# A change to a kernel

A Trainium2 kernel in raw Bass. Each change is traced through the code before it is run; then its result is given, and at the end why.

## The inputs

From the reference program:

~~~python
D_MODEL = 1024
BATCH = 1
SEQ = 256
DEPTH = 2
GRID_W = 64
CTX_LEN = 256
N_MIXERS = 2
N_ATTN_LAYERS = (DEPTH + N_MIXERS - 1) // N_MIXERS
N_RET_LAYERS = DEPTH // N_MIXERS
HEAD_DIM = 64
N_HEADS = D_MODEL // HEAD_DIM
N_KV_HEADS = N_HEADS // 4
GQA_GROUP = N_HEADS // N_KV_HEADS
WINDOW = 128
ATTN_BLOCK = 128
ATTN_PROJ = (N_HEADS + 2 * N_KV_HEADS) * HEAD_DIM
RET_HEADS = D_MODEL // 256
RET_QK_DIM = D_MODEL // RET_HEADS
RET_V_DIM = 2 * D_MODEL // RET_HEADS
RET_VWIDTH = 2 * D_MODEL
RET_CHUNK = 128
RET_PROJ = 2 * D_MODEL + 2 * RET_VWIDTH
D_FF = -(-8 * D_MODEL // (3 * 256)) * 256
ROPE_BASE = 10000.0
EPS = 1e-6
NEG_INF = -1e30
CHUNK = 64
WIN_CHUNKS = WINDOW // CHUNK
BAND = (WIN_CHUNKS + 1) * CHUNK
ATTN_WIDTH = D_MODEL // 2
N_Q_HEADS = ATTN_WIDTH // HEAD_DIM
N_KV_HEADS_2 = N_Q_HEADS // 4
KV_WIDTH = N_KV_HEADS_2 * HEAD_DIM
LRU_WIDTH = D_MODEL
LRU_BLOCKS = 16
LRU_BLOCK = LRU_WIDTH // LRU_BLOCKS
CONV_WIDTH = 4
LRU_C = 8.0
N_MEM = 256
def setup_inputs(seed=0):
    out = dict(first_inputs(seed))
    for name, value in second_inputs(seed + 1).items():
        if name != "x":
            out[name + "_2"] = value
    return out
def setup_inputs(seed=0):
    import zlib
    import numpy as np
    out = dict(_drawn_inputs(seed))
    spreads = {}
    factors = {'norm1_g': 6.348,
     'norm2_g': 5.336,
     'attn_q_norm': 8.0,
     'attn_k_norm': 8.0,
     'attn_sink': 8.0,
     'ret_gn_g': 8.0,
     'gate_bias_2': 3.754,
     'attn_sinks_2': 200.0,
     'lru_ba_2': 64.0,
     'lru_bx_2': 200.0,
     'mem_norm_2': 8.0,
     'ffn1_norm_2': 8.0,
     'w_attn_out_2': 12.498,
     'conv_w_2': 7.709,
     'conv_b_2': 64.0,
     'lru_wa_2': 8.0,
     'lru_wx_2': 24.435,
     'lru_lambda_2': 8.0,
     'ffn2_norm_2': 8.0,
     'w_lru_out_2': 2.852}
    for name, (base, spread) in spreads.items():
        noise = np.random.default_rng([zlib.crc32(name.encode()), seed]).standard_normal(out[name].shape)
        drawn = base * np.exp(spread * noise) if base else spread * noise
        out[name] = jnp.asarray(drawn.astype(out[name].dtype))
    for name, factor in factors.items():
        out[name] = (out[name] * factor).astype(out[name].dtype)
    return out
~~~

## The kernel

This version passes the check below. Parts that the changes do not touch are left out, as marked.

~~~python
from contextlib import ExitStack
import numpy as np
import concourse.bass as bass
from concourse import mybir
F32 = mybir.dt.float32
F32R = mybir.dt.float32r
ALU = mybir.AluOpType
ACT = mybir.ActivationFunctionType
P = 128
D = 1024
DC = D // P
S = 256
FF = 2816
FC = FF // P
COLS = 256
KCH = 4
SLOTS = 4
LAG = 3
# ... lines 19 to 21 left out
RH, RQ, RV = 4, 256, 512
# ... lines 23 to 27 left out
def shape_constants():
    tok = np.arange(S)
# ... lines 30 to 65 left out
class Job:
    def __init__(self, unit_chunks, ends, iters, acts_from=0):
        self.unit_chunks = unit_chunks
        self.ends = ends
        self.iters = iters
        self.body = len(unit_chunks)
# ... lines 72 to 74 left out
    def unit(self, l, it, p):
        return self.unit0 + p + it * self.body + (l * self.unit_step if self.unit_step else 0)
# ... lines 77 to 80 left out
    def done(self, l=None):
        return self.taken(l, self.iters - 1, self.per - 1)
# ... lines 83 to 133 left out
        name, it, p = side_unit(k)
# ... lines 135 to 155 left out
def build(nc, a, out, const_at):
    J = JOBS
    st = ExitStack()
    with st:
        def sb(name, shape, dt=F32, on=st):
            return on.enter_context(nc.sbuf_tensor(name, shape, dt))
        def sem(name):
            return st.enter_context(nc.semaphore(name))
        raw = sb("raw", [P, SLOTS, KCH, COLS])
        w_hi = sb("w_hi", [P, SLOTS, KCH, COLS], F32R)
        w_lo = sb("w_lo", [P, SLOTS, KCH, COLS], F32R)
        xT = sb("xT", [P, DC, 2 * S])
        h_hi = sb("h_hi", [P, DC, 2 * S], F32R)
        h_lo = sb("h_lo", [P, DC, 2 * S], F32R)
# ... lines 170 to 201 left out
        def arena(*parts):
            with ExitStack() as on:
                return [sb(n, s, d, on) for n, s, d in parts]
# ... lines 205 to 213 left out
        probs = arena(("p_skip", [P, 10 * 2 * S + 4 * 256 + 4 * 2 * S + 8 * S], F32), ("probs", [P, 4, 2 * S], F32))[1]
        r_q, r_k, r_v, r_g, cos_r, sin_r, swp, rot, r_d, r_p = arena(
            ("r_q", [P, DC, S], F32), ("r_k", [P, DC, 2 * S], F32), ("r_v", [P, 4, 2 * D], F32), ("r_g", [P, 16, S], F32),
            ("cos_r", [P, 2, S], F32), ("sin_r", [P, 2, S], F32), ("swp", [P, 2, S], F32), ("rot", [P, 2, S], F32),
            ("r_d", [P, 4, S], F32), ("r_p", [P, 4, S], F32))
        r_d2 = arena(("d_skip", [P, 72 * S], F32), ("r_d2", [P, 4, S], F32))[1]
        r_ds = [r_d, r_d2]
        r_y = arena(("r_skip", [P, 72 * S + 4 * S], F32), ("r_y", [P, 2, 2 * S], F32))[1]
        (gates, gy, XR, XC, R, GI, k_d, v_2, km, vm, probs2, probs_t2, bias2) = arena(
            ("gates", [P, 24, S], F32), ("gy", [P, DC, S], F32), ("XR", [P, DC, S + 4], F32), ("XC", [P, DC, S], F32),
# ... lines 224 to 229 stand in the diff
        q_2 = rows[:, 0:D].rearrange("p (c t) -> p c t", c=4)
        cq_2 = rows[:, D:2 * D].rearrange("p (c t) -> p c t", c=4)
        window = act_buf
        sq_of = act_buf[:].rearrange("p a (c t) -> p a c t", c=2)
        v_T = std
        nf_m = rows[:, 0:2 * D].rearrange("p (c t) -> p c t", t=S)
        z_hi = h_hi[:].rearrange("p c (u t) -> p (c u) t", u=2)
        z_lo = h_lo[:].rearrange("p c (u t) -> p (c u) t", u=2)
        acc = st.enter_context(nc.psum_tensor("acc", [P, 2, 2, 512], F32))
        wk = st.enter_context(nc.psum_tensor("wk", [P, 4, 512], F32))
        sc_ps = [wk[:, 0], wk[:, 1]]
        pt_ps = [wk[:, 2], acc[:, 0, 1]]
        o_ps = [wk[:, 3], acc[:, 1, 1]]
        ro_ps = [[wk[:, 2], wk[:, 3]], [acc[:, 1, 0], acc[:, 1, 1]]]
        ry_ps = [[acc[:, 0, 0], acc[:, 0, 1]]] * (RH - 1) + [[wk[:, 0], wk[:, 1]]]
        load = [sem(f"load{k}") for k in range(SLOTS)]
        hi_done = sem("hi_done")
        lo_done = sem("lo_done")
        units_used = sem("units_used")
        acc_free = sem("acc_free")
        x_done = sem("x_done")
        in_x, in_c, in_m = sem("in_x"), sem("in_c"), sem("in_m")
        in_prm0, in_prm, in_ones, in_const = sem("in_prm0"), sem("in_prm"), sem("in_ones"), sem("in_const")
        in_attn, in_tabs, in_rope = sem("in_attn"), sem("in_tabs"), sem("in_rope")
        setup = sem("setup")
        prm_t, prm_ok = sem("prm_t"), sem("prm_ok")
        turned = sem("turned")
        c_ok, c_hi_ok, c_lo_ok = sem("c_ok"), sem("c_hi_ok"), sem("c_lo_ok")
        soft_a, soft_v = sem("soft_a"), sem("soft_v")
        ada_sum, mod_ok, gain_ok = sem("ada_sum"), sem("mod_ok"), sem("gain_ok")
        sq_ok = sem("sq_ok")
        sqb_ok = sem("sqb_ok")
        ss_ok = sem("ss_ok")
        std_ok, rstd_ok = sem("std_ok"), sem("rstd_ok")
        nf_ok, nh_ok, h_ok = sem("nf_ok"), sem("nh_ok"), sem("h_ok")
        hsq, hss, hstd, hrec, hback, hn, hperm, hrot, hqk, kd_ok = [sem(k) for k in (
            "hsq", "hss", "hstd", "hrec", "hback", "hn", "hperm", "hrot", "hqk", "kd_ok")]
        s_ok, m_raw, m_ok, p_ok, den_ok, rec_ok, pn_ok, t_ok, pt_ok = [sem(k) for k in (
            "s_ok", "m_raw", "m_ok", "p_ok", "den_ok", "rec_ok", "pn_ok", "t_ok", "pt_ok")]
        o_ok, o_hi_ok, o_done = sem("o_ok"), sem("o_hi_ok"), sem("o_done")
        hid_hi_ok, hid_ok = sem("hid_hi_ok"), sem("hid_ok")
        swp_ok, rot_ok, rope_ok = sem("swp_ok"), sem("rot_ok"), sem("rope_ok")
        dx_in, dx_e, dc_e, d_ok, rs_ok, rp_ok, ro_ok = [sem(k) for k in ("dx_in", "dx_e", "dc_e", "d_ok", "rs_ok", "rp_ok", "ro_ok")]
        dx_a, bn_ok, mv_ok, gs_ok, gr_ok, y_ok, yt_ok, z_ok, zh_ok, z_done = [sem(k) for k in (
            "dx_a", "bn_ok", "mv_ok", "gs_ok", "gr_ok", "y_ok", "yt_ok", "z_ok", "zh_ok", "z_done")]
        cur_ok, conv_ok, xch_ok, xc_ok, zero_ok = [sem(k) for k in ("cur_ok", "conv_ok", "xch_ok", "xc_ok", "zero_ok")]
        e2_ok, cl_ok, mu_ok, gx_ok, b_ok, scan_ok, lru_ok, lruh_ok, lru_done = [sem(k) for k in (
# ... lines 277 to 283 stand in the diff
            return a["shape_constants"][:, o:o + n]
        def chunks(w, k0, nk):
            return w[k0 * P:(k0 + nk) * P, :].rearrange("(k p) n -> p k n", p=P)
        def groups_first():
            gs = []
            for h in range(HEADS):
                for ctx in range(2):
                    half = slice(64 * (h % 2), 64 * (h % 2) + 64)
                    keys = slice(S, 2 * S) if ctx else slice(0, 2 * S)
                    tiles = range(2, 4) if ctx else range(4)
                    gs.append(dict(
# ... lines 295 to 300 left out
                        hi=h_hi[:, h // 2, :], lo=h_lo[:, h // 2, :]))
            return gs
        def groups_window():
            gs = []
            for h in range(WH):
                half = slice(64 * (h % 2), 64 * (h % 2) + 64)
                gs.append(dict(
                    q=[q_2[half, h // 2, r * P:(r + 1) * P] for r in range(2)], k=k_d[half, h // 4, :], nk=S,
                    mask=[bias2[:, h % 2, r * S:(r + 1) * S] for r in range(2)], bias=True, sink=sink_l[:, h:h + 1],
                    scale=HD ** -0.5, v=[v_2[:, t, 64 * (h // 4):64 * (h // 4) + 64] for t in range(2)],
                    out=o_ps[h // 2 % 2][half, 0:S], pair=h // 2, last=h % 2, probs=probs2, probs_t=probs_t2,
                    acc=o_ps[h // 2 % 2][:, 0:S], hi=h_hi[:, h // 2, 0:S], lo=h_lo[:, h // 2, 0:S]))
            return gs
        def groups_memory():
            gs = []
            for h in range(MH):
                gs.append(dict(
                    q=[cq_2[:, h, r * P:(r + 1) * P] for r in range(2)], k=km[:, h, :], nk=S, mask=[nomask[:, :]] * 2,
                    sink=None, scale=P ** -0.5, v=[vm[:, t, P * h:P * h + P] for t in range(2)],
                    out=o_ps[h % 2][:, 0:S], pair=PAIRS_WIN + h, last=True, probs=probs2, probs_t=probs_t2, acc=o_ps[h % 2][:, 0:S],
                    hi=h_hi[:, 4 + h, 0:S], lo=h_lo[:, 4 + h, 0:S]))
            return gs
        def normed_in(n, half):
            return nf if not half else nf_c if isinstance(n, int) else nf_m
        def norm_sums(n, half):
            return wk[:, 2 if half else 3, 0:S]
        def attn_base(which, l):
            if which == "first":
                return 0, 0
            return ITEMS0 + l * (ITEMS_WIN + ITEMS_MEM), PAIRS0 + l * (PAIRS_WIN + PAIRS_MEM)
        T_LAG, N_LAG, O_LAG, H_LAG, L_LAG = 3, 2, 5, 7, 8
        def attn_steps(groups):
# ... lines 333 to 338 stand in the diff
            def stream(name, src, l=None):
                job = J[name]
                def one(it):
                    for p in range(job.body):
                        sp.wait_ge(lo_done, job.unit(l, it, p) + 1)
                        s = src(l, it, p)
                        slot = raw[:, p % SLOTS]
                        dst = slot[:, 0:s.shape[1], :] if s.shape[2] == COLS else \
                            slot[:, 0:2, :].rearrange("p k n -> p (k n)").rearrange("p (c j) -> p c j", j=64)
                        sp.dma_start(dst, s).then_inc(load[p % SLOTS], 16)
                if job.iters == 1:
# ... lines 350 to 395 left out
            with sp.Fori(0, LAYERS2) as l:
# ... lines 397 to 407 left out
                def kvlru(l, it, p):
# ... lines 409 to 420 left out
            for r in range(2):
                sp.wait_ge(fin_ok, 2 * (r + 1))
                sp.dma_start(out[0, r * P:(r + 1) * P, :], rows[:, r * D:(r + 1) * D]).then_inc(stored, 16)
            sp.wait_ge(stored, 32)
        @block.gpsimd
        def _(pool):
            def tokens(dst, src, s):
                for r in range(2):
                    pool.dma_start(dst[:, r * D:(r + 1) * D], src[0, r * P:(r + 1) * P, :]).then_inc(s, 16)
# ... lines 430 to 458 left out
            for n, name in enumerate(("ahead", "behind", "since")):
                pool.dma_start(rows[:, n * 512:(n + 1) * 512], const(name)).then_inc(in_tabs, 16)
            pool.wait_ge(acc_free, J["dn0"].done())
            for name, t in (("cos_r", cos_r), ("sin_r", sin_r)):
                pool.dma_start(t[:].rearrange("p c t -> p (c t)"), const(name)).then_inc(in_rope, 16)
# ... lines 464 to 469 stand in the diff
                for h in range(WH):
                    if h == 2:
                        pool.wait_ge(scan_ok, 8 + l * 8)
                        pool.tensor_tensor(XC[:], XR[:, :, 0:S], gy[:], ALU.mult).then_inc(lru_ok, 1)
                        pool.wait_ge(lruh_ok, 1 + l)
                        pool.tensor_tensor(h_lo[:, :, S:2 * S], XC[:], h_hi[:, :, S:2 * S], ALU.subtract).then_inc(lru_done, 1)
# ... lines 476 to 478 left out
                    pool.tensor_tensor(bias2[:, h % 2, :], alibi[:, :], slopes[:, h:h + 1].broadcast_to((P, 2 * S)), ALU.mult)\
                        .then_inc(bias_ok, 1)
        @block.tensor
        def _(pe):
            def unit_ready(job, l, it, p):
                pe.wait_ge(lo_done, job.unit(l, it, p) + SLOTS + 1)
            def slot_free(job, l, it, b):
                pe.wait_ge(acc_free, job.block(l, it, b) + 1)
            def product(name, l=None, hi=h_hi, lo=h_lo, tok=slice(0, S), rows_of=None, needs=None, normed=None, squared=False):
                job = J[name]
                per = job.body // job.per
                def one(it):
                    for p in range(job.body):
# ... lines 492 to 494 left out
                        if needs:
                            pe.wait_ge(*needs(u, b))
# ... lines 497 to 499 left out
                        if tokens_major:
                            for n, r in enumerate(tokens_major):
                                packed = len(tokens_major) > 2
                                o = acc[:, b % 2, n // 2, (n % 2) * S:(n % 2) * S + S] if packed else acc[:, b % 2, n, 0:S]
                                for k in range(nk):
                                    x = slice(r * P, (r + 1) * P)
                                    kk = u * KCH + k
                                    for i, (xs, ws) in enumerate(((hi, w_hi), (hi, w_lo), (lo, w_hi))):
                                        mm = pe.matmul(o, xs[:, kk, x], ws[:, s, k, :],
                                                       start=(u == 0 and k == 0 and i == 0 and not (packed and n % 2)),
                                                       stop=(last and k == nk - 1 and i == 2), skip_group_check=packed)
                        else:
                            t = tok if not callable(tok) else tok(b)
                            for cb in range(2):
                                o = acc[:, b % 2, cb, 0:t.stop - t.start]
                                for k in range(nk):
# ... lines 516 to 519 left out
                                    for i, (ws, xs) in enumerate(((w_hi, hi), (w_hi, lo), (w_lo, hi))):
                                        mm = pe.matmul(o, ws[:, s, k, c], xs[:, kk, t],
# ... lines 522 to 535 left out
            def modulation_unit(name, it, p):
# ... lines 537 to 541 left out
                for k in range(KCH):
                    for i, ws in enumerate((w_hi, w_lo)):
                        mm = pe.matmul(acc[0:4, b % 2, 0, 0:S], c_parts[:, u * KCH + k, :], ws[:, p % SLOTS, k, :],
# ... lines 545 to 551 left out
            def sum_squares(name, l, n):
                blocks = J[name].iters * J[name].per
                pe.wait_ge(sqb_ok, squared_before(name, l) + n + 1)
                for c in range(2):
                    mm = pe.matmul(wk[:, 3, 0:S], ones[:, :], sq_of[:, n % 2, c, :], start=(n == 0 and c == 0),
# ... lines 557 to 559 left out
            def norm(n, half, l=None):
                pe.wait_ge(sq_ok, n + 1 if l is None else 7 + l)
                src, dst = normed_in(n, half), norm_sums(n, half)
                for c in range(DC):
                    mm = pe.matmul(dst, ones[:, :], src[:, c, :], start=(c == 0), stop=(c == DC - 1))
                mm.then_inc(ss_ok, 1)
            def turn_in(src, s, banks):
                pe.wait_ge(s, 32)
                for g in range(4):
# ... lines 569 to 572 left out
                    dst = banks[g].rearrange("p (c t) -> p c t", c=2)
                    for c in range(2):
                        for r in range(2):
                            f = r * D + (2 * g + c) * P
                            mm = pe.transpose(dst[:, c, r * P:(r + 1) * P], src[:, f:f + P], ident[:, :])
                    mm.then_inc(turned, 1)
            def attention(which, groups, l=None, beside=None, turns={}):
                first, pair0 = attn_base(which, l)
                again = which != "first"
                items = [(g, r) for g in range(len(groups)) for r in range(2)]
                for i in attn_steps(groups):
                    if i < len(items):
                        g, r = items[i]
                        G = groups[g]
                        if i >= 2 or again:
                            pe.wait_ge(m_raw, first + i - 1)
                        pe.matmul(sc_ps[i % 2][:, 0:G["nk"]], G["q"][r], G["k"], start=True, stop=True).then_inc(s_ok, 1)
                    j = i - T_LAG
                    if 0 <= j < len(items):
                        g, r = items[j]
                        G = groups[g]
                        pe.wait_ge(pn_ok, first + j + 1)
                        if j >= 2 or again:
                            pe.wait_ge(pt_ok, first + j - 1)
                        for t in range(G["nk"] // P):
                            mm = pe.transpose(pt_ps[j % 2][:, t * P:(t + 1) * P], G["probs"][:, j % 4, t * P:(t + 1) * P], ident[:, :])
                        for n, (name, c) in enumerate(turns.get(j, [])):
                            mm = turn_chunk(name, c, pt_ps[j % 2][:, S + 2 * n:S + 2 * n + 2])
                        mm.then_inc(t_ok, 1)
                    g = group_at(i, O_LAG, groups)
                    if g is not None:
                        G = groups[g]
                        tiles = G["nk"] // P
                        pe.wait_ge(pt_ok, first + 2 * g + 2)
                        if G["pair"] >= 2 or again:
                            pe.wait_ge(o_done, pair0 + G["pair"] - 1)
                        for t in range(tiles):
                            mm = pe.matmul(G["out"], G["v"][t], G["probs_t"][:, g % 2, t, :], start=(t == 0),
                                           stop=(t == tiles - 1), skip_group_check=True)
                        mm.then_inc(o_ok, 1)
                    if beside:
                        beside(i)
# ... lines 615 to 619 left out
            def turn_parameters(dst, tiles):
                for t in tiles:
                    n = (P, CUR, CUR, PRM3)[t]
                    mm = pe.transpose(dst[:, t * P:t * P + n], prm_rows[0:n, t, :], ident[0:n, 0:n])
# ... lines 624 to 637 left out
            for c in range(16):
                mm = turn_chunk("ada0a", c, wk[:, 0, 2 * c:2 * c + 2])
# ... lines 640 to 679 left out
            def scores(h):
                pe.wait_ge(rope_ok, 8)
                for kt in range(4):
                    if h and kt % 2 == 0:
                        pe.wait_ge(rp_ok, 2 * (h - 1) + kt // 2 + 1)
                    for d in range(2):
                        mm = pe.matmul(wk[:, kt // 2, (kt % 2) * S:(kt % 2) * S + S], r_k[:, 2 * h + d, kt * P:(kt + 1) * P],
# ... lines 687 to 689 left out
            def values(h):
                pe.wait_ge(acc_free, J["rv"].done())
                pe.wait_ge(rp_ok, 2 * h + 2)
                if h == 1:
                    pe.wait_ge(acc_free, J["rg"].done())
                for r in range(2):
                    if h >= 2:
                        pe.wait_ge(y_ok, 2 * (h - 2) + r + 1)
                    for kt in range(4):
                        mm = pe.matmul(ro_ps[h % 2][r], r_p[:, kt, r * P:(r + 1) * P], r_v[:, kt, RV * h:RV * (h + 1)],
                                       start=(kt == 0), stop=(kt == 3))
                    mm.then_inc(ro_ok, 1)
            def turn_y(h):
                if h:
                    pe.wait_ge(z_ok, h)
                else:
                    pe.wait_ge(acc_free, J["rg"].done())
                for r in range(2):
                    pe.wait_ge(y_ok, 2 * h + r + 1)
                    for c in range(4):
                        o = ry_ps[h][c // 2][:, (c % 2) * S + r * P:(c % 2) * S + (r + 1) * P]
                        mm = pe.transpose(o, r_y[:, r, c * P:(c + 1) * P], ident[:, :])
                mm.then_inc(yt_ok, 1)
# ... lines 713 to 723 left out
            mem = slice(S, 2 * S)
            with pe.Fori(0, LAYERS2) as l:
# ... lines 726 to 732 left out
                product("yr", l)
                product("q", l)
                job = J["kvlru"]
                slot_free(job, l, 0, 0)
                slot_free(job, l, 0, 1)
                for p in range(2):
                    unit_ready(job, l, 0, p)
                    for cb in range(2):
                        for k in range(KCH):
                            for i, (ws, xs) in enumerate(((w_hi, h_hi), (w_hi, h_lo), (w_lo, h_hi))):
                                mm = pe.matmul(acc[:, cb, 0, 0:S], ws[:, p, k, cb * P:(cb + 1) * P], xs[:, p * KCH + k, 0:S],
                                               start=(p == 0 and k == 0 and i == 0), stop=(p == 1 and k == KCH - 1 and i == 2))
                    mm.then_inc(units_used, 1)
# ... lines 746 to 752 stand in the diff
                            slot_free(job, l, 0, b)
                        o = acc[:, b % 2, (c % 4) // 2, (c % 2) * S:(c % 2) * S + S]
                        for i, (w, x) in enumerate(((wh, h_hi), (wh, h_lo), (wl, h_hi))):
# ... lines 756 to 769 stand in the diff
                product("w_out", l, tok=mem, needs=lambda u, b: (mg_done, 2 * u + 2 + l * 4), squared=True)
                product("gub", l, normed=8 * (NORMS1 + 3) + l * 32)
                product("dnb", l, hi=hid_hi, lo=hid_lo, needs=lambda u, b: (hid_ok, 33 + min(2 * u + 2, 11) + l * 22), squared=True)
            pe.wait_ge(nf_ok, 8 * (NORM_LAST + 1))
            for r in range(2):
                for c in range(DC):
                    g = 2 * r + c // 4
                    mm = pe.transpose(wk[:, g, (c % 4) * P:(c % 4 + 1) * P] if g < 3 else acc[:, 0, 0, (c % 4) * P:(c % 4 + 1) * P],
                                      nf[:, c, r * P:(r + 1) * P], ident[:, :])
                    if c % 4 == 3:
                        mm.then_inc(fin_t, 1)
        @block.scalar
        def _(act):
            def split(job, l, it, p):
                s, nk = p % SLOTS, job.unit_chunks[p]
                act.wait_ge(load[s], job.loaded(l, it, p))
                act.wait_ge(units_used, job.unit(l, it, p) + 1)
# ... lines 787 to 795 stand in the diff
                act.wait_ge(units_used, job.unit(l, it, job.ends[b]) + SLOTS + 1)
            def ending(job, e):
                return [b for b in range(job.per) if job.ends[b] == e]
            def step(name, evac, l, it, p):
                job = J[name]
                if name == "kvlru" and p >= 2:
                    split_diag(job, l, p)
                else:
                    split(job, l, it, p)
            def evacuate(name, evac, l, it, e):
                for b in ending(J[name], e):
                    if evac:
                        block_done(J[name], l, it, b)
                        evac(l, it, b)
            def head(name, l=None, prev=None, prev_evac=None):
                for p in range(LAG):
                    step(name, None, l, 0, p)
                    if prev:
                        evacuate(prev, prev_evac, l, J[prev].iters - 1, J[prev].body + p - LAG)
            def rest(name, evac, l=None, table=None, between=()):
                job = J[name]
                if table:
                    act.preload_act_table(table)
                for p in range(LAG, job.body):
                    step(name, evac, l, 0, p)
                    evacuate(name, evac, l, 0, p - LAG)
                def one(it):
                    for p in range(job.body):
                        step(name, evac, l, it, p)
                        if p < LAG:
                            evacuate(name, evac, l, it - 1, job.body + p - LAG)
                        else:
                            evacuate(name, evac, l, it, p - LAG)
                for n, other in enumerate(between):
                    if n:
                        one(n)
                    other()
                start = max(len(between), 1)
                if job.iters > start:
                    with act.Fori(start, job.iters) as it:
                        one(it)
# ... lines 837 to 869 left out
            def attention(which, groups, l=None, beside=None, turns={}):
                first, pair0 = attn_base(which, l)
                again = which != "first"
                group0 = first // 2 if which == "first" else ITEMS0 // 2 + l * ((ITEMS_WIN + ITEMS_MEM) // 2)
                items = [(g, r) for g in range(len(groups)) for r in range(2)]
                for i in attn_steps(groups):
                    if beside:
                        beside(i)
                    if i < len(items):
                        g, r = items[i]
                        G = groups[g]
                        act.wait_ge(m_ok, first + i + 1)
                        pr = G["probs"][:, i % 4, 0:G["nk"]]
                        act.activation(pr, pr, ACT.Exp, bias=snm[:, i % 8:i % 8 + 1], accum_out=ssum[:, i % 8:i % 8 + 1])\
                            .then_inc(p_ok, 1)
                        if G["sink"] is not None:
                            act.activation(ses[:, i % 8:i % 8 + 1], G["sink"], ACT.Exp, bias=snm[:, i % 8:i % 8 + 1]).then_inc(p_ok, 1)
                        else:
                            act.activation(ses[:, i % 8:i % 8 + 1], nomask[:, 0:1], ACT.Copy).then_inc(p_ok, 1)
                    j = i - T_LAG
                    if 0 <= j < len(items):
                        g, r = items[j]
                        G = groups[g]
                        tiles = G["nk"] // P
                        act.wait_ge(t_ok, first + j + 1)
                        if g >= 2 or again:
                            act.wait_ge(o_ok, group0 + g - 1)
                        for n, (name, c) in enumerate(turns.get(j, [])):
                            act.copy(mod[:, SIDE.index(name), c, :], pt_ps[j % 2][:, S + 2 * n:S + 2 * n + 2])
                        act.copy(G["probs_t"][:, g % 2, 0:tiles, r * P:(r + 1) * P],
                                 pt_ps[j % 2][:, 0:tiles * P].rearrange("p (t q) -> p t q", q=P)).then_inc(pt_ok, 1)
                    g = group_at(i, H_LAG, groups)
                    if g is not None and groups[g]["last"]:
                        act.wait_ge(o_ok, group0 + g + 1)
                        act.copy(groups[g]["hi"], groups[g]["acc"]).then_inc(o_hi_ok, 1)
# ... lines 905 to 977 left out
            def kvlru(l, it, b):
# ... lines 979 to 985 left out
                else:
                    dst, bias = (R, BA) if b < 4 else (GI, BX)
# ... lines 988 to 1091 left out
            with act.Fori(0, LAYERS2) as l:
# ... lines 1093 to 1111 left out
                act.copy(h_hi[:, :, S:2 * S], XC[:]).then_inc(xch_ok, 1)
# ... lines 1113 to 1115 left out
                head("gates", l, "kvlru", kvlru)
# ... lines 1117 to 1124 left out
                    act.activation(XR[:, :, 0:S], XR[:, :, 0:S], ACT.Sqrt, scale=-1.0, bias=ones[:, 0:1]).then_inc(mu_ok, 1)
                rest("gates", gates_e, l, ACT.Sigmoid, [a_squared, a_itself, multiplier])
                head("cq", l, "gates", gates_e)
                act.wait_ge(lru_ok, 1 + l)
# ... lines 1129 to 1137 stand in the diff
                head("w_out", l, "mem_out", mem_out)
                rest("w_out", squared("w_out"), l)
                act.preload_act_table(ACT.Sqrt)
                head("gub", l, "w_out", squared("w_out"))
# ... lines 1142 to 1150 left out
        def _(dve):
            def split(job, l, it, p):
                s, nk = p % SLOTS, job.unit_chunks[p]
# ... lines 1154 to 1166 stand in the diff
                dve.wait_ge(units_used, job.unit(l, it, job.ends[b]) + SLOTS + 1)
            def ending(job, e):
                return [b for b in range(job.per) if job.ends[b] == e]
            def step(name, l, it, p):
                job = J[name]
                if name == "kvlru" and p >= 2:
                    split_diag(job, l, p)
                else:
                    split(job, l, it, p)
            def evacuate(name, evac, l, it, e):
                for b in ending(J[name], e):
                    if evac:
                        block_done(J[name], l, it, b)
                        evac(l, it, b)
            def head(name, l=None, prev=None, prev_evac=None):
                for p in range(LAG):
                    step(name, l, 0, p)
                    if prev:
                        evacuate(prev, prev_evac, l, J[prev].iters - 1, J[prev].body + p - LAG)
            def rest(name, evac, l=None, between=()):
                job = J[name]
                for p in range(LAG, job.body):
                    step(name, l, 0, p)
                    evacuate(name, evac, l, 0, p - LAG)
                def one(it):
                    for p in range(job.body):
                        step(name, l, it, p)
                        if p < LAG:
                            evacuate(name, evac, l, it - 1, job.body + p - LAG)
                        else:
                            evacuate(name, evac, l, it, p - LAG)
                for n, other in enumerate(between):
                    if n:
                        one(n)
                    other()
                start = max(len(between), 1)
                if job.iters > start:
                    with dve.Fori(start, job.iters) as it:
                        one(it)
# ... lines 1206 to 1208 left out
            def norm(n, half, gain_of, shift=None, split_out=True, layer=0, between=None):
# ... lines 1210 to 1214 left out
                def normed(c):
                    dve.scalar_tensor_tensor(nf_n[:, c, :], xT[:, c, t], gain_of(c), rstd[:], ALU.mult, ALU.mult).then_inc(nf_ok, 1)
# ... lines 1217 to 1231 left out
            def attention(which, groups, l=None, beside=None):
# ... lines 1233 to 1235 left out
                for i in attn_steps(groups):
                    if i < len(items):
                        g, r = items[i]
                        G = groups[g]
# ... lines 1240 to 1250 left out
                    done = 0 <= j < len(items)
# ... lines 1252 to 1264 left out
                    if done:
# ... lines 1266 to 1268 left out
                        dve.tensor_scalar(pr, pr, srec[:, k:k + 1], None, ALU.mult).then_inc(pn_ok, 1)
                    g = group_at(i, L_LAG, groups)
                    if g is not None and groups[g]["last"]:
                        G = groups[g]
                        dve.wait_ge(o_hi_ok, pair0 + G["pair"] + 1)
                        dve.tensor_tensor(G["lo"], G["acc"], G["hi"], ALU.subtract).then_inc(o_done, 1)
# ... lines 1275 to 1300 left out
            def gate_up(name, T, n0):
                def evac(l, it, b):
# ... lines 1303 to 1307 left out
                    dve.tensor_tensor(buf, buf, acc[:, 1, :, 0:T], ALU.mult).then_inc(acc_free, 1)
                    dve.wait_ge(hid_hi_ok, n + 1)
                    dve.tensor_tensor(hid_lo[:, bass.ts(it, 2), 0:T], buf, hid_hi[:, bass.ts(it, 2), 0:T], ALU.subtract).then_inc(hid_ok, 1)
                return evac
            def rope(n0, dst):
                def evac(l, it, b):
                    n = n0 + 2 * it + b
                    dve.wait_ge(swp_ok, n + 1)
                    dve.tensor_tensor(rot[:], acc[:, b % 2, :, 0:S], cos_r[:], ALU.mult).then_inc(acc_free, 1)
                    dve.tensor_tensor(swp[:], swp[:], sin_r[:], ALU.mult).then_inc(rot_ok, 1)
                    dve.wait_ge(rot_ok, n + 1)
                    dve.tensor_tensor(dst[:, bass.ts(it, 4), 0:S][:, 2 * b:2 * b + 2, :], rot[:], swp[:], ALU.add).then_inc(rope_ok, 1)
                return evac
            def branch(i):
                job = J[("attn_out", "lru_out", "mem_out")[i]]
# ... lines 1323 to 1329 stand in the diff
                    if i == 2:
                        dve.wait_ge(acc_free, job.taken(l, it, b))
                        dve.wait_ge(sum2_ok, 1 + b + l * 4)
                        dve.tensor_tensor(bb(0), bb(0), bb(2), ALU.add).then_inc(mg_ok, 1)
                        dve.wait_ge(mgh_ok, 1 + b + l * 4)
                        dve.tensor_tensor(h_lo[:, 2 * b:2 * b + 2, S:2 * S], bb(0), h_hi[:, 2 * b:2 * b + 2, S:2 * S],
                                          ALU.subtract).then_inc(mg_done, 1)
                return evac
            def modulations(n, layer, src, c0, c1):
# ... lines 1339 to 1341 left out
                for k, norm_g in ((0, prm[:, 0, NORM1 + 8 * layer:NORM1 + 8 * layer + 8]), (1, prm[:, 3, NORM2 + 8 * layer:NORM2 + 8 * layer + 8])):
                    if c0 <= 8 + 24 * k < c1:
                        dve.scalar_tensor_tensor(gain[:, layer, k], mod[:, layer, 8 + 24 * k:16 + 24 * k, :], 1.0,
                                                 norm_g.unsqueeze(2).broadcast_to((P, DC, 2)), ALU.add, ALU.mult).then_inc(gain_ok, 1)
# ... lines 1346 to 1354 left out
            dve.memset(smx[:], 0.0).then_inc(lo_done, SLOTS)
            dve.memset(snm[:], 0.0).then_inc(units_used, SLOTS)
            dve.memset(sden[:], 0.0).then_inc(acc_free, 2)
            dve.wait_ge(prm_t, 1)
            dve.tensor_copy(prm[:, 0, :], wk[:, 3, 0:P]).then_inc(prm_ok, 1)
# ... lines 1360 to 1376 left out
            dve.tensor_copy(prm[:, 1:3, 0:CUR], wk[:, 0, P:3 * P].rearrange("p (t n) -> p t n", t=2)[:, :, 0:CUR]).then_inc(prm_ok, 1)
            dve.tensor_copy(prm[:, 3, 0:PRM3], wk[:, 0, 3 * P:3 * P + PRM3]).then_inc(prm_ok, 1)
            dve.wait_ge(prm_ok, 3)
            dve.tensor_copy(soft_in[:, 8:24].rearrange("p (l n) -> p l n", l=2), prm[:, 1:3, LAM:LAM + 8]).then_inc(soft_ok, 1)
            dve.wait_ge(in_prm, 16 * PRM_DMAS)
            dve.wait_ge(soft_ok, 1)
            dve.scalar_tensor_tensor(soft_t[:], soft_in[:], -1.0, soft_in[:], ALU.mult, ALU.min).then_inc(soft_v, 1)
# ... lines 1384 to 1469 left out
            for h in range(RH + 2):
                if h < RH:
                    dve.wait_ge(d_ok, h + 1)
                    for b in range(2):
# ... lines 1474 to 1476 left out
                        dve.scalar_tensor_tensor(r_p[:, 2 * b:2 * b + 2, :], wk[:, b, :].rearrange("p (k n) -> p k n", k=2), RQ ** -0.5,
                                                 r_ds[h % 2][:, 2 * b:2 * b + 2, :], ALU.mult, ALU.mult).then_inc(rp_ok, 1)
# ... lines 1479 to 1491 left out
                if h >= 2:
                    g = h - 2
                    dve.wait_ge(acc_free, J["rg"].done())
# ... lines 1495 to 1497 left out
                    for c in range(4):
                        dve.scalar_tensor_tensor(z[:, c, :], ry_ps[g][c // 2][:, (c % 2) * S:(c % 2 + 1) * S],
                                                 prm[:, 3, GN_G + 4 * g + c:GN_G + 4 * g + c + 1], r_g[:, 4 * g + c, :],
                                                 ALU.mult, ALU.mult).then_inc(z_ok if c == 3 else z_part, 1)
# ... lines 1502 to 1508 left out
                if h >= 2:
                    dve.wait_ge(zh_ok, g + 1)
                    dve.tensor_tensor(z_lo[:, 4 * g:4 * g + 4, :], z, z_hi[:, 4 * g:4 * g + 4, :], ALU.subtract).then_inc(z_done, 1)
# ... lines 1512 to 1519 left out
            with dve.Fori(0, LAYERS2) as l:
# ... lines 1521 to 1527 left out
                    return lambda c: cur[:, col + c:col + c + 1]
                norm(n0, 0, gain_in(FFN1_N), between=lambda c: step("gua", l, 0, c // 2 - 1) if c in (2, 4, 6) else None)
                rest("gua", gate_up("gua", S, 22), l)
                head("dna", l, "gua", gate_up("gua", S, 22))
# ... lines 1532 to 1537 stand in the diff
                rest("memv", None, l)
                head("xr", l, "memv", None)
                rest("xr", None, l)
                head("yr", l, "xr", None)
                def conv(w):
                    for c in range(DC):
                        src, tap = XR[:, c, 1 + w:1 + w + S], cur[:, CONV_W + 8 * w + c:CONV_W + 8 * w + c + 1]
                        if w == 0:
                            ins = dve.tensor_scalar(XC[:, c, :], src, tap, cur[:, CONV_B + c:CONV_B + c + 1], ALU.mult, ALU.add)
                        else:
                            dve.wait_ge(conv_ok, 8 * (w - 1) + c + 1 + l * 32)
                            ins = dve.scalar_tensor_tensor(XC[:, c, :], src, tap, XC[:, c, :], ALU.mult, ALU.add)
                        ins.then_inc(conv_ok, 1)
                dve.memset(XR[:, :, 0:4], 0.0).then_inc(pad_ok, 1)
                dve.wait_ge(pad_ok, 1 + l)
                dve.wait_ge(acc_free, J["xr"].done(l))
                conv(0)
# ... lines 1555 to 1562 stand in the diff
                head("gates", l, "kvlru", None)
                def clamp():
                    dve.wait_ge(e2_ok, 8 + l * 16)
                    dve.tensor_scalar(XR[:, :, 0:S], XR[:, :, 0:S], 1.0, None, ALU.min).then_inc(cl_ok, 1)
                def multiply():
# ... lines 1568 to 1571 left out
                    dve.tensor_tensor(GI[:], GI[:], XR[:, :, 0:S], ALU.mult).then_inc(b_ok, 1)
                def scan():
                    dve.wait_ge(e2_ok, 16 + l * 16)
                    dve.wait_ge(b_ok, 2 + l * 2)
                    for c in range(DC):
# ... lines 1577 to 1589 stand in the diff
                head("w_out", l, "mem_out", branch(2))
                rest("w_out", residual2(1.0, 2), l)
                head("gub", l, "w_out", residual2(1.0, 2))
                norm(n0 + 3, 0, gain_in(FFN2_N))
# ... lines 1594 to 1598 left out
            for g in range(4):
                dve.wait_ge(fin_t, g + 1)
                dve.tensor_copy(rows[:, g * 512:(g + 1) * 512], wk[:, g, :] if g < 3 else acc[:, 0, 0, :]).then_inc(fin_ok, 1)
# ... lines 1602 to 1621 left out
~~~

## The check

Each version is built for the chip and then run in the instruction-level simulator with its race detector on. The run must end, and the outputs must be finite and agree with the reference within bounds. A version can fail by a data race, a semaphore race, a deadlock, NaN or inf, wrong values, a read of memory that it has not written, or a refusal by the build. The simulator fills memory that was never written with NaN and refuses most reads of bytes that still belong to an earlier tile.

## Change 1, to the kernel above

~~~diff
--- before.py
+++ after.py
@@ -224,6 +224,7 @@
             ("R", [P, DC, S], F32), ("GI", [P, DC, S], F32), ("k_d", [P, 2, S], F32),
             ("v_2", [P, 2, P], F32), ("km", [P, MH, S], F32), ("vm", [P, 2, 512], F32), ("probs2", [P, 4, S], F32),
             ("probs_t2", [P, 2, 2, S], F32), ("bias2", [P, 2, 2 * S], F32))
+        w_diag = arena(("g_skip", [P, 8 * S], F32), ("w_diag", [P, 2, 2, D], F32R))[1]
         tabs = rows[:, 0:3 * 2 * S].rearrange("p (t m n) -> p t m n", t=3, m=2)
         ahead, behind, since = tabs[:, 0], tabs[:, 1], tabs[:, 2]
         back_c = rows[:, 3 * 2 * S:4 * 2 * S].rearrange("p (m n) -> p m n", m=2)
@@ -277,7 +278,7 @@
             "e2_ok", "cl_ok", "mu_ok", "gx_ok", "b_ok", "scan_ok", "lru_ok", "lruh_ok", "lru_done")]
         vt_ok, v2_ok, bias_ok = sem("vt_ok"), sem("v2_ok"), sem("bias_ok")
         sum2_ok, mg_ok, mgh_ok, mg_done = [sem(k) for k in ("sum2_ok", "mg_ok", "mgh_ok", "mg_done")]
-        clear_ok, soft_ok, pad_ok, z_part = [sem(k) for k in ("clear_ok", "soft_ok", "pad_ok", "z_part")]
+        soft_ok, pad_ok, z_part = [sem(k) for k in ("soft_ok", "pad_ok", "z_part")]
         fin_t, fin_ok, stored = sem("fin_t"), sem("fin_ok"), sem("stored")
         def const(name):
             o, n = const_at[name]
@@ -333,6 +334,11 @@
             return range(2 * len(groups) - 2 + L_LAG + 1)
         def group_at(i, lag, groups):
             return (i - lag) // 2 if (i - lag) % 2 == 0 and 0 <= (i - lag) // 2 < len(groups) else None
+        OUT_UNITS = J["lru_out"].body * J["lru_out"].iters
+        def out_step(k):
+            return 4 * k
+        def split_step(k):
+            return min(max(out_step(k - SLOTS) + 1, 0), out_step(OUT_UNITS) - 1)
         block = st.enter_context(nc.Block())
         @block.sync
         def _(sp):
@@ -464,6 +470,8 @@
             pool.wait_ge(d_ok, RH)
             tokens(rows, a["mem_2"], in_m)
             with pool.Fori(0, LAYERS2) as l:
+                pool.wait_ge(xch_ok, 1 + l)
+                pool.tensor_tensor(h_lo[:, :, S:2 * S], XC[:], h_hi[:, :, S:2 * S], ALU.subtract).then_inc(xc_ok, 1)
                 pool.wait_ge(acc_free, J["kvlru"].done(l))
                 pool.tensor_tensor(GI[:], GI[:], XC[:], ALU.mult).then_inc(gx_ok, 1)
                 first, _ = attn_base("second", l)
@@ -746,7 +754,7 @@
                 pe.wait_ge(xc_ok, 1 + l)
                 for p in range(2, 4):
                     unit_ready(job, l, 0, p)
-                    wh, wl = [w[:, p].rearrange("p k n -> p (k n)") for w in (w_hi, w_lo)]
+                    wh, wl = w_diag[:, p - 2, 0], w_diag[:, p - 2, 1]
                     for c in range(DC):
                         b = 2 * (p - 1) + c // 4
                         if c % 4 == 0:
@@ -756,14 +764,32 @@
                             mm = pe.matmul(o, w[:, c * P:(c + 1) * P], x[:, c, mem], start=(i == 0), stop=(i == 2))
                     mm.then_inc(units_used, 1)
                 product("gates", l)
-                product("cq", l)
+                pe.wait_ge(acc_free, J["kvlru"].done(l))
                 for r in range(2):
                     mm = pe.transpose(wk[:, 3, r * P:(r + 1) * P], v_T[:, r * P:(r + 1) * P], ident[:, :])
                 mm.then_inc(vt_ok, 1)
-                product("lru_out", l, tok=mem, needs=lambda u, b: (lru_done, 1 + l))
+                product("cq", l)
                 pe.wait_ge(acc_free, J["cq"].done(l))
+                pe.wait_ge(lru_done, 1 + l)
                 pe.wait_ge(v2_ok, 1 + l)
-                attention("second", groups_window() + groups_memory(), l)
+                def recurrence_out(i):
+                    for k in range(OUT_UNITS):
+                        if out_step(k) != i:
+                            continue
+                        job, (it, p) = J["lru_out"], divmod(k, J["lru_out"].body)
+                        b, u = divmod(p, 2)
+                        if u == 0:
+                            slot_free(job, l, it, b)
+                        unit_ready(job, l, it, p)
+                        for cb in range(2):
+                            o, c = acc[:, b % 2, 0, cb * S:(cb + 1) * S], slice(cb * P, (cb + 1) * P)
+                            for kc in range(KCH):
+                                for n, (ws, xs) in enumerate(((w_hi, h_hi), (w_hi, h_lo), (w_lo, h_hi))):
+                                    mm = pe.matmul(o, ws[:, p % SLOTS, kc, c], xs[:, u * KCH + kc, mem],
+                                                   start=(u == 0 and cb == 0 and kc == 0 and n == 0),
+                                                   stop=(u == 1 and kc == KCH - 1 and n == 2), skip_group_check=True)
+                        mm.then_inc(units_used, 1)
+                attention("second", groups_window() + groups_memory(), l, recurrence_out)
                 _, pair0 = attn_base("second", l)
                 product("attn_out", l, needs=lambda u, b: (o_done, pair0 + PAIRS_WIN + (PAIRS_MEM if b else 0)))
                 product("mem_out", l, hi=h_hi[:, 4:8, :], lo=h_lo[:, 4:8, :])
@@ -787,9 +813,9 @@
                 act.copy(w_hi[:, s, 0:nk, :], raw[:, s, 0:nk, :]).then_inc(hi_done, 1)
             def split_diag(job, l, p):
                 act.wait_ge(load[p], job.loaded(l, 0, p))
-                act.wait_ge(zero_ok, 1 + (p - 2) + l * 2)
+                act.wait_ge(zero_ok, 1 + l)
                 src = raw[:, p, 0:2, :].rearrange("p k n -> p (k n)").rearrange("p (c j) -> p c j", j=64)
-                dst = w_hi[:, p].rearrange("p k n -> p (k n)").rearrange("p (c j) -> p c j", j=P)
+                dst = w_diag[:, p - 2, 0].rearrange("p (c j) -> p c j", j=P)
                 act.copy(dst[0:64, :, 0:64], src[0:64])
                 act.copy(dst[64:128, :, 64:128], src[64:128]).then_inc(hi_done, 1)
             def block_done(job, l, it, b):
@@ -1129,9 +1155,15 @@
                 act.copy(h_hi[:, :, S:2 * S], XC[:]).then_inc(lruh_ok, 1)
                 rest("cq", cq_e, l)
                 head("lru_out", l, "cq", cq_e)
-                rest("lru_out", None, l)
-                head("attn_out", l, "lru_out", None)
-                attention("second", groups_window() + groups_memory(), l)
+                def recurrence_out(i):
+                    for k in range(OUT_UNITS + LAG):
+                        it, p = divmod(k, J["lru_out"].body)
+                        if k >= LAG and split_step(k) == i:
+                            if k < OUT_UNITS:
+                                step("lru_out", None, l, it, p)
+                            else:
+                                step("attn_out", None, l, 0, k - OUT_UNITS)
+                attention("second", groups_window() + groups_memory(), l, recurrence_out)
                 rest("attn_out", None, l)
                 head("mem_out", l, "attn_out", None)
                 rest("mem_out", mem_out, l)
@@ -1154,13 +1186,9 @@
                 dve.wait_ge(hi_done, job.unit(l, it, p) + 1)
                 dve.tensor_tensor(w_lo[:, s, 0:nk, :], raw[:, s, 0:nk, :], w_hi[:, s, 0:nk, :], ALU.subtract).then_inc(lo_done, 1)
             def split_diag(job, l, p):
-                dve.wait_ge(units_used, job.unit(l, 0, p) + 1)
-                dve.memset(w_hi[:, p].bitcast(F32), 0.0).then_inc(zero_ok, 1)
-                dve.memset(w_lo[:, p].bitcast(F32), 0.0).then_inc(clear_ok, 1)
                 src = raw[:, p, 0:2, :].rearrange("p k n -> p (k n)").rearrange("p (c j) -> p c j", j=64)
-                hi, lo = [w[:, p].rearrange("p k n -> p (k n)").rearrange("p (c j) -> p c j", j=P) for w in (w_hi, w_lo)]
+                hi, lo = [w_diag[:, p - 2, n].rearrange("p (c j) -> p c j", j=P) for n in range(2)]
                 dve.wait_ge(hi_done, job.unit(l, 0, p) + 1)
-                dve.wait_ge(clear_ok, 1 + (p - 2) + l * 2)
                 dve.tensor_tensor(lo[0:64, :, 0:64], src[0:64], hi[0:64, :, 0:64], ALU.subtract)
                 dve.tensor_tensor(lo[64:128, :, 64:128], src[64:128], hi[64:128, :, 64:128], ALU.subtract).then_inc(lo_done, 1)
             def block_done(job, l, it, b):
@@ -1323,7 +1351,8 @@
                 def evac(l, it, b):
                     bb = (lambda k: gates[:, 8 * k + 2 * b:8 * k + 2 * b + 2, :]) if job.iters == 1 else \
                         (lambda k: gates[:, 8 * k:8 * k + 8, :][:, bass.ts(it, 4), :][:, 2 * b:2 * b + 2, :])
-                    dve.tensor_tensor(bb(i), bb(i), acc[:, b % 2, :, 0:S], ALU.mult).then_inc(acc_free, 1)
+                    out = acc[:, b % 2, 0, :].rearrange("p (c t) -> p c t", c=2) if i == 1 else acc[:, b % 2, :, 0:S]
+                    dve.tensor_tensor(bb(i), bb(i), out, ALU.mult).then_inc(acc_free, 1)
                     if i == 0:
                         dve.wait_ge(acc_free, job.taken(l, it, b))
                         dve.tensor_tensor(bb(0), bb(0), bb(1), ALU.add).then_inc(sum2_ok, 1)
@@ -1532,6 +1561,7 @@
                 norm(n0 + 1, 1, gain_in(MEM_N))
                 rest("dna", residual2(0.5, 2), l)
                 head("memk", l, "dna", residual2(0.5, 2))
+                dve.memset(w_diag[:].bitcast(F32), 0.0).then_inc(zero_ok, 1)
                 rest("memk", None, l)
                 head("memv", l, "memk", None)
                 norm(n0 + 2, 0, gain_in(MIX_N))
@@ -1555,8 +1585,6 @@
                 rest("yr", None, l, [lambda: conv(1), lambda: conv(2)])
                 head("q", l, "yr", None)
                 conv(3)
-                dve.wait_ge(xch_ok, 1 + l)
-                dve.tensor_tensor(h_lo[:, :, S:2 * S], XC[:], h_hi[:, :, S:2 * S], ALU.subtract).then_inc(xc_ok, 1)
                 rest("q", None, l)
                 head("kvlru", l, "q", None)
                 rest("kvlru", None, l)
@@ -1577,13 +1605,22 @@
                         dve.tensor_tensor_scan(XR[:, c, 0:S], R[:, c, :], GI[:, c, :], 0.0, ALU.mult, ALU.add).then_inc(scan_ok, 1)
                 rest("gates", None, l, [lambda: None, clamp, multiply, scan])
                 head("cq", l, "gates", None)
+                dve.wait_ge(vt_ok, 1 + l)
+                dve.tensor_copy(v_2[:].rearrange("p r n -> p (r n)"), wk[:, 3, 0:S]).then_inc(v2_ok, 1)
                 rest("cq", None, l)
                 head("lru_out", l, "cq", None)
-                dve.wait_ge(vt_ok, 1 + l)
-                dve.tensor_copy(v_2[:].rearrange("p r n -> p (r n)"), wk[:, 3, 0:S]).then_inc(v2_ok, 1)
-                rest("lru_out", branch(1), l)
-                head("attn_out", l, "lru_out", branch(1))
-                attention("second", groups_window() + groups_memory(), l)
+                def recurrence_out(i):
+                    for k in range(OUT_UNITS + LAG):
+                        it, p = divmod(k, J["lru_out"].body)
+                        if k >= LAG and split_step(k) == i:
+                            if k < OUT_UNITS:
+                                step("lru_out", l, it, p)
+                            else:
+                                step("attn_out", l, 0, k - OUT_UNITS)
+                        if k < OUT_UNITS and p % 2 and out_step(k) + 1 == i:
+                            block_done(J["lru_out"], l, it, p // 2)
+                            branch(1)(l, it, p // 2)
+                attention("second", groups_window() + groups_memory(), l, recurrence_out)
                 rest("attn_out", branch(0), l)
                 head("mem_out", l, "attn_out", branch(0))
                 rest("mem_out", branch(2), l)
~~~

### Trace

1. Hunks in order.
- Arena: adds `w_diag` [P,2,2,D] F32R behind an 8*S skip.
- Semaphores: `clear_ok` removed.
- Helpers: `OUT_UNITS`, `out_step`, `split_step` added.
- Pool: takes over `h_lo[:, :, S:2 * S]` = XC − h_hi and `xc_ok`.
- PE kvlru: `wh, wl` come from `w_diag`.
- PE: the v_T transposes into wk[:,3] move before cq. The lru_out product becomes `recurrence_out` inside the second attention, using acc[:, b%2, 0] only.
- ACT: `split_diag` writes `w_diag` and waits `zero_ok` 1+l. lru_out splits and three attn_out splits run beside attention.
- DVE: `split_diag` loses its memsets and its `units_used` and `clear_ok` waits. `branch(1)` reads one bank. One `w_diag` memset comes after head memk. The h_lo subtraction is removed, the v_2 copy moves, and a `recurrence_out` is added.

2. Bytes of `w_diag`. The skip is 8*256 = 2048 floats and the size is 4096 floats, so it covers floats 2048 to 6143. `gates` [P,24,S] is floats 0 to 6143, so `w_diag` is gates rows 8..23. In the older arena the same floats are `r_k` (r_q 2048 floats, r_k 4096), dead by the layers loop. The arena peak does not grow.

3. Does the memset destroy live gates? In layer 1, layer 0's last uses of rows 8..23 are DVE `branch` reads, earlier on the same queue and followed by many waits through PE. The ACT writer `gates_e` finished before those. Whether `hid` shares the arena is in left-out lines. Even so, head memk has evacuated dna's last block after `block_done`, so PE has read hid by then. Closed as far as printed lines show.

4. Does `gates_e` overwrite `w_diag` while PE reads it? gates_e for block 0 follows `act.wait_ge(units_used, ...)` for a gates unit, and PE issues gates after all kvlru matmuls. The tensor engine page of the Trainium skill states that matmuls complete in program order, so the diagonal reads are over.

5. Zeros before blocks. `zero_ok` rises by 1 per layer and ACT waits 1+l. DVE writes `lo` after `dve.wait_ge(hi_done, job.unit(l, 0, p) + 1)`, and that increment follows ACT's `zero_ok` wait, so DVE's own memset is ordered as well. Off-diagonal zeros reach PE through `lo_done`. The block writes are [64, 8, 64] into a (8,128) view of D = 1024; shapes match. The removed `units_used` wait guarded w_hi/w_lo slots 2 and 3, which are no longer written here; the gates splits that next write them wait for kvlru's own units.

6. Pool subtraction. Both operands are in SBUF, legal for GpSimd, and the same form serves `lru_done`. XC is complete because `xch_ok` comes after ACT copied XC into h_hi. Is PE done with h_lo's memory half, read by memv? ACT's head xr evacuates memv before that copy, and the same matmuls read both halves. Pool's earlier work in the iteration is none, and in layer 1 it is layer 0's bias loop, which finishes with layer 0's attention. PE waits `xc_ok` 1+l, given once per layer. Closed.

7. v_T transposes. v_T is `std`, written by ACT in kvlru; PE now waits `acc_free` ≥ kvlru.done(l). wk[:,3] was last used by the norm sums, consumed before. DVE waits `vt_ok` after head cq, whose three splits need only gates units consumed. PE reaches the transposes before any cq matmul, and gates evacuation is on ACT in head cq, before ACT's `lru_ok` wait. No cycle. PE waits `v2_ok` before attention writes o_ps[0] = wk[:,3].

8. Step numbers. Eight window plus four memory heads make 12 groups, so steps run 0..30. lru_out has 4 blocks of 2 units, 8 units. PE units fall at 0,4,...,28. Splits for k=3..10 fall at 0,1,5,9,13,17,21,25. Evacuations fall at 5,13,21,29. All lie within 0..30, so nothing is dropped; head supplies k=0,1,2, and k=8,9,10 are attn_out's three, after which `rest("attn_out")` starts at LAG.

9. Deadlock at step 5: ACT's beside splits k=5 and waits unit 1, used at PE step 4. PE step 4 needs m_raw of item 2, pn_ok of item 1 (DVE step 3) and unit 1 split in head. None needs step 5 of ACT or DVE. DVE evacuates block 0 there after unit 1, then splits k=5 after ACT's same-step copy; ACT's beside is at the head of its step.
Middle, step 17: ACT splits attn_out 0 after unit 4 (PE step 16). PE step 16 takes slot_free for block 2, needing block 0 evacuated at DVE step 5.
Late, step 25: attn_out 2 waits unit 6 (step 24); PE at 25 needs o_done of pair 4, group 8, DVE step 24. Step 29: block 3 waits unit 7 at 28. Every wait points to an earlier step, or from DVE to ACT's start of the same one. Where DVE calls `beside` is left out, but either end of the step satisfies this.

10. PSUM banks. Attention uses wk[0..3], acc[:,0,1] and acc[:,1,1]; lru_out uses acc[:,0,0] and acc[:,1,0]. Disjoint. cq's readers of these banks are done by the `acc_free` cq.done wait. DVE reads block b while PE writes the other acc half; reuse waits slot_free.

11. Accumulation. `start` is true only at u=0, cb=0, kc=0, n=0. By the PSUM page this clears bits for the whole 2 KiB bank, so cb=1's first matmul overwrites columns 256..511, and later ones add. No second start hits the bank before unit 2b+1 ends. `branch(1)` reads 512 columns as (c=2, t=256), matching bb(1) [P,2,256].

12. Operand half: lru_out reads h_hi/h_lo columns S:2S, while attention outputs write 0:S. PE waits `lru_done` 1+l before the attention; Pool gives it at h==2, after `scan_ok` and `lruh_ok`, as the old product also needed before attention. The next writers of S:2S are in mem_out's merge, after all lru_out matmuls.

13. attn_out after attention writes acc[:,0,1] and acc[:,1,1]. Block 0 waits windows' `o_done`, and PE has already waited `pt_ok` for the last group; block 1 waits all pairs. `branch(0)` adds bb(1) after `acc_free` has passed lru_out's blocks.

14. Weighing: no fault was found. The riskiest new access is `w_diag` over live `gates`/`r_k` bytes, closed by the gates `units_used` wait in `block_done` and by the memset standing after dna's evacuation. The remaining doubt is in unseen arena lines. The forecast is that the version passes.

Verdict before the run: it passes the check (chance of passing: 83 in 100).

### Result

The version passed the check.

## Why change 1 passed

A near version deadlocked:

~~~text
DeadlockException: Deadlock detected!
simulate(): machine quiescent with 9 timeline(s) still parked — deadlock:
  Core 0: DVE waits for ACT, ACT waits for DVE.
  The program has branches, so an instruction said to be still to come may never run.
  Core 0: DVE is stuck at I-16772 (TensorTensor, kernel.py:1187): hi_done (Sem104) is 448 and must be >= 449. ACT I-12231 (TensorCopy, kernel.py:813) adds 1 on each pass of its loop, and ACT is stuck in that loop at I-13172; 138 more instructions would add to it.
[cut]
~~~

From that version to this one:

~~~diff
--- before.py
+++ after.py
@@ -338,4 +338,6 @@
         def out_step(k):
             return 4 * k
+        def split_step(k):
+            return min(max(out_step(k - SLOTS) + 1, 0), out_step(OUT_UNITS) - 1)
         block = st.enter_context(nc.Block())
         @block.sync
@@ -469,6 +471,4 @@
             tokens(rows, a["mem_2"], in_m)
             with pool.Fori(0, LAYERS2) as l:
-                pool.wait_ge(acc_free, J["dna"].done(l))
-                pool.memset(w_diag[:].bitcast(F32), 0.0).then_inc(zero_ok, 1)
                 pool.wait_ge(xch_ok, 1 + l)
                 pool.tensor_tensor(h_lo[:, :, S:2 * S], XC[:], h_hi[:, :, S:2 * S], ALU.subtract).then_inc(xc_ok, 1)
@@ -1159,5 +1159,5 @@
                     for k in range(OUT_UNITS + LAG):
                         it, p = divmod(k, J["lru_out"].body)
-                        if k >= LAG and min(out_step(k - SLOTS) + 1, 4 * OUT_UNITS - 1) == i:
+                        if k >= LAG and split_step(k) == i:
                             if k < OUT_UNITS:
                                 step("lru_out", None, l, it, p)
@@ -1562,4 +1562,5 @@
                 rest("dna", residual2(0.5, 2), l)
                 head("memk", l, "dna", residual2(0.5, 2))
+                dve.memset(w_diag[:].bitcast(F32), 0.0).then_inc(zero_ok, 1)
                 rest("memk", None, l)
                 head("memv", l, "memk", None)
@@ -1612,5 +1613,5 @@
                     for k in range(OUT_UNITS + LAG):
                         it, p = divmod(k, J["lru_out"].body)
-                        if k >= LAG and min(out_step(k - SLOTS) + 1, 4 * OUT_UNITS - 1) == i:
+                        if k >= LAG and split_step(k) == i:
                             if k < OUT_UNITS:
                                 step("lru_out", l, it, p)
~~~

The fragile place is the split schedule beside attention. `hi_done` and `lo_done` are waited for by running unit number, so every unit must be split exactly once, in order. `head` supplies k=0..2; for k=3, `out_step(k - SLOTS) + 1` is 4·(−1)+1 = −3, and no attention step is −3. `max(..., 0)` in `split_step` moves it to step 0, so splits fall at 0, 1, 5, 9, 13, 17, 21, 25, all within steps 0 to 30.

The near version's `min(out_step(k - SLOTS) + 1, 4 * OUT_UNITS - 1) == i` has no lower bound, so ACT and DVE both drop unit 3. After units 0 to 2, ACT's copy for k=4 makes `hi_done` one less than DVE's `job.unit(l, it, p) + 1` asks. The message shows that gap, 448 against 449, at a TensorTensor fed by the ACT TensorCopy, which fits `split`. DVE stops; ACT, later in the same loop, waits for DVE, likely on an attention semaphore. PE would also miss `lo_done` for unit 3.

The deciding rule, a count that must include every unit, comes from the code. The message gives the missing increment; that k=3 is the dropped unit is derived, and k=4 as the stuck wait is likely.

On a chip. No chip run of this version is shown, and a pass in the simulator leaves that open.

The trace in hindsight. The forecast was right. Step 8 decided it: it lists "splits for k=3..10 fall at 0,1,5,9,13,17,21,25" and checks them against steps 0 to 30, with `head` covering k=0,1,2. Recounting gives the same eight steps and evacuations at 5, 13, 21, 29. Step 9's order also recounts correctly for the waits it lists. Its closing "Every wait" is too wide for attention's own waits: ACT's `t_ok` wait at step i is met by PE in that same step, before PE's `beside(i)`, so no cycle comes of it. It did not remark that k=3 reaches step 0 only through the lower clamp. Steps 3 and 6 rested partly on left-out lines (where `hid` lies, the evacuations in head xr), and step 9 noted the unprinted place of DVE's `beside` call. The pass settles those doubts for the simulator only.

To carry over. When unit splits move from a loop into a computed step schedule, evaluate the formula for every index, the first ones after the head included, and check that each lands once on a step that the loop visits, because counted semaphores fall short by one for each unit missed.
